# A change to a kernel

A Trainium2 kernel in raw Bass. Each change is traced through the code before it is run; then its result is given, and at the end why.

## The inputs

From the reference program:

~~~python
D_MODEL = 1024
BATCH = 1
SEQ = 256
DEPTH = 1
HEAD_DIM = 64
N_Q_HEADS = 8
N_KV_HEADS = 2
Q_PER_KV = N_Q_HEADS // N_KV_HEADS
ATTN_WIDTH = N_Q_HEADS * HEAD_DIM
KV_WIDTH = N_KV_HEADS * HEAD_DIM
WINDOW = 128
ATT_BLOCK = 128
CHUNK = 128
N_SG_GROUPS = 8
SG_GROUP_DIM = 64
SG_WIDTH = N_SG_GROUPS * SG_GROUP_DIM
SPLIT_SIZES = (ATTN_WIDTH, KV_WIDTH, KV_WIDTH, SG_WIDTH, SG_WIDTH, D_MODEL, D_MODEL)
IN_WIDTH = sum(SPLIT_SIZES)
SPLIT_POINTS = tuple(int(v) for v in np.cumsum(SPLIT_SIZES)[:-1])
N_EXPERTS = 32
TOP_K = 4
D_EXPERT = D_MODEL
SWIGLU_LIMIT = 7.0
SWIGLU_ALPHA = 1.702
MOE_BLOCK = 256
NORM_EPS = 1e-6
kernel_name = 'hybrid_gmlp_swa_sink_moe_block'
_drawn_inputs = setup_inputs
def setup_inputs(seed: int = 0) -> dict:
    key = jax.random.key(seed)
    ks = jax.random.split(key, 28)
    L, D, E, I = DEPTH, D_MODEL, N_EXPERTS, D_EXPERT
    nrm = lambda k, shape, s: jax.random.normal(k, shape, jnp.float32) * s
    gain = lambda k, shape: 1.0 + 0.05 * jax.random.normal(k, shape, jnp.float32)
    return {
        'x': nrm(ks[0], (BATCH, SEQ, D), 1.0),
        'c': nrm(ks[1], (BATCH, D), 1.0),
        'w_mod': nrm(ks[2], (L, D, 6 * D), D ** -0.5),
        'b_mod': nrm(ks[3], (L, 6 * D), 0.02),
        'g_pre_mix': gain(ks[4], (L, D)),
        'g_post_mix': gain(ks[5], (L, D)),
        'w_in': nrm(ks[6], (L, D, IN_WIDTH), D ** -0.5),
        'b_in': nrm(ks[7], (L, IN_WIDTH), 0.02),
        'attn_sinks': nrm(ks[8], (L, N_Q_HEADS), 0.5),
        'sg_ln_g': gain(ks[9], (L, SG_WIDTH)),
        'sg_ln_b': nrm(ks[10], (L, SG_WIDTH), 0.02),
        'sg_w': nrm(ks[11], (L, N_SG_GROUPS, CHUNK, CHUNK), CHUNK ** -0.5),
        'sg_b': gain(ks[12], (L, N_SG_GROUPS, CHUNK)),
        'w_br_attn': nrm(ks[13], (L, ATTN_WIDTH, D), ATTN_WIDTH ** -0.5),
        'w_br_sg': nrm(ks[14], (L, SG_WIDTH, D), SG_WIDTH ** -0.5),
        'w_out': nrm(ks[15], (L, D, D), D ** -0.5),
        'b_out': nrm(ks[16], (L, D), 0.02),
        'g_pre_ffn': gain(ks[17], (L, D)),
        'g_post_ffn': gain(ks[18], (L, D)),
        'w_router': nrm(ks[19], (L, D, E), D ** -0.5),
        'b_router': nrm(ks[20], (L, E), 0.01),
        'w_mlp1': nrm(ks[21], (L, E, D, 2 * I), D ** -0.5),
        'b_mlp1': nrm(ks[22], (L, E, 2 * I), 0.02),
        'w_mlp2': nrm(ks[23], (L, E, I, D), I ** -0.5),
        'b_mlp2': nrm(ks[24], (L, E, D), 0.02),
    }
def setup_inputs(seed=0):
    import zlib
    import numpy as np
    out = dict(_drawn_inputs(seed))
    spreads = {}
    factors = {'b_mlp1': 5.979, 'b_mlp2': 8.0}
    for name, (base, spread) in spreads.items():
        noise = np.random.default_rng([zlib.crc32(name.encode()), seed]).standard_normal(out[name].shape)
        drawn = base * np.exp(spread * noise) if base else spread * noise
        out[name] = __import__('jax').numpy.asarray(drawn.astype(out[name].dtype))
    for name, factor in factors.items():
        out[name] = (out[name] * factor).astype(out[name].dtype)
    return out
~~~

## The kernel

This version passes the check below. Parts that the changes do not touch are left out, as marked.

~~~python
from contextlib import ExitStack
import numpy as np
import concourse.bass as bass
import concourse.mybir as mybir
F32 = mybir.dt.float32
I32 = mybir.dt.int32
ACT = mybir.ActivationFunctionType
ALU = mybir.AluOpType
AX = mybir.AxisListType
P = 128
SEQ, D = 256, 1024
TT = SEQ // P
KT = D // P
HEADS, KV_HEADS, HD = 8, 2, 64
GROUPS, SGW = 8, 512
EXPERTS, TOP_K = 32, 4
BLK = 32
MAX_BLOCKS = SEQ // BLK
HALF = 512
NQ, QW = 4, D // 4
QUARTER = 32
ALPHA, LIMIT, EPS = 1.702, 7.0, 1e-6
SLOTS, PIECE = 6, KT * D
FRONT_SLOTS = 3
# ... lines 25 to 27 left out
MOD_EARLY, IN_PIECES, MOD_LATE = [0, 1], [2, 3, 4, 5], [6, 7, 8, 9]
BR_PIECE, OUT_PIECE, FRONT_PIECES = 10, 11, 12
V_C, V_GPREMIX, V_BQ, V_BK, V_BU, V_BG, V_ROWS = 0, 8, 16, 20, 21, 25, 41
def layer_program(nc, t, out):
    ctx = ExitStack()
    with ctx:
        def sb(name, shape, dt=F32):
            return ctx.enter_context(nc.sbuf_tensor(name, shape, dt))
        def sem(name):
            return ctx.enter_context(nc.semaphore(name))
        W = sb("weight_slots", [P, SLOTS, KT, D])
        h2 = sb("h2", [P, TT, D])
        ident = sb("ident", [P, P])
        slot_iota = sb("slot_iota", [P, SEQ])
# ... lines 42 to 47 stand in the diff
        bsel = sb("bsel", [P, 4, BLK])
        work_sb = sb("work_sb", [P, 7, QW])
        xg_rows, xgT, gbuf, sig, lbuf, actT, y_sb = (work_sb[:, i, :] for i in range(7))
# ... lines 51 to 57 stand in the diff
        lgT = work_flat[0:EXPERTS, 256:512]
        wr = work_flat[:, 512:768].rearrange("p (k e) -> p k e", k=KT)
        b2_sb = work_flat[0:EXPERTS, 768:1792]
        front = W[:, FRONT_SLOTS:SLOTS, :, :].rearrange("p s k n -> p (s k n)")
        place = [0]
        def fb(*dims):
            n = int(np.prod(dims))
            a = front[:, place[0]:place[0] + n]
            place[0] += n
            assert place[0] <= FRONT_SLOTS * PIECE, place[0]
            names = [f"d{i}" for i in range(len(dims))]
# ... lines 69 to 74 stand in the diff
        at = place[0] - 2 * TT * D
        pT = front[:, at:at + 24 * P].rearrange("p (i q) -> p i q", i=24)
        at = place[0]
        qT = fb(4, SEQ)
        kT, kT_swapped = fb(SEQ), fb(SEQ)
        v_tok = fb(TT, P)
        uT = fb(4, SEQ)
# ... lines 82 to 99 stand in the diff
        vec_rows = fb(P)
        vecT = fb(P)
        modT = fb(16)
        branch = fb(SEQ)
        f_small = fb(320)
# ... lines 105 to 112 left out
        csig, cact = fcols(KT), fcols(KT)
# ... lines 114 to 118 left out
        sinkp = fcols(2 * HEADS).rearrange("p (b h) -> p b h", b=2)
        stats = fcols(TT * 6).rearrange("p (t c) -> p t c", t=TT)
        mv = fcols(TT * 2).rearrange("p (t c) -> p t c", t=TT)
        ln_rstd = fcols(TT)
        sm = [0]
# ... lines 124 to 130 stand in the diff
        revidx = scols(EXPERTS)
        lg = scols(TT, EXPERTS)
        picked = scols(TT, EXPERTS)
        chosen = scols(TT, EXPERTS)
# ... lines 135 to 140 stand in the diff
        bigf = big.rearrange("p b n -> p (b n)")
        mod_ps = banks[:, 3, :]
        bank_g, bank_l, bank_y, bank_x = (banks[:, b, 0:QW] for b in range(4))
        turned_g = bank_g
        y_ps = bigf.rearrange("p (t n) -> p t n", t=TT)
        sums = big.rearrange("p q (t n) -> p q t n", t=TT)
        park = nc.dram_tensor("parked", (P, (TT + 1) * D), F32).ap()
        slot_full = [sem(f"slot_full_{s}") for s in range(SLOTS)]
        br_sg_full = sem("br_sg_full")
        distance_ready = sem("distance_ready")
        early_issued, rest_issued = sem("early_issued"), sem("rest_issued")
        x_in, vecs_in, bmod_in, sgw_in, cols_in = map(sem, (
            "x_in", "vecs_in", "bmod_in", "sgw_in", "cols_in"))
        consts_ready, masked_w = sem("consts_ready"), sem("masked_w")
        dve_step, act_step, pool_step = sem("dve_step"), sem("act_step"), sem("pool_step")
        sq_ready, xn_ready, xnT_full = sem("sq_ready"), sem("xn_ready"), sem("xnT_full")
        cact_ready, csig_ready = sem("cact_ready"), sem("csig_ready")
        k_swapped = sem("k_swapped")
        root_in, root_out = sem("root_in"), sem("root_out")
        mod_full, mod_ready = sem("mod_full"), sem("mod_ready")
        mod_evac, modT_full, late_in, lgT_full, lgT_ready = map(sem, (
            "mod_evac", "modT_full", "late_in", "lgT_full", "lgT_ready"))
        hT_dve, hT_act = sem("hT_dve"), sem("hT_act")
        z_full, z_evac = sem("z_full"), sem("z_evac")
        scores_full, logits_ready, probs_exp, probs_ready = map(sem, (
            "scores_full", "logits_ready", "probs_exp", "probs_ready"))
        negm_ready, sink_exp = sem("negm_ready"), sem("sink_exp")
        pT_full, pT_evac = sem("pT_full"), sem("pT_evac")
        att_full, att_evac = sem("att_full"), sem("att_evac")
        vsg_biased, vsg_gelu, vsg_ready, v_ready = map(sem, (
            "vsg_biased", "vsg_gelu", "vsg_ready", "v_ready"))
        mix_full, ysg_ready = sem("mix_full"), sem("ysg_ready")
        mod_rows_ready, rowb_full, rowb_evac = map(sem, (
            "mod_rows_ready", "rowb_full", "rowb_evac"))
        br_full, merged_ready = sem("br_full"), sem("merged_ready")
        y_full, y_biased, ysq_ready = sem("y_full"), sem("y_biased"), sem("ysq_ready")
        x1_ready, x1sq_ready, h2_ready = sem("x1_ready"), sem("x1sq_ready"), sem("h2_ready")
        h2T_full, h2T_evac = sem("h2T_full"), sem("h2T_evac")
        logits_full, lg_ready = sem("logits_full"), sem("lg_ready")
        negtop_ready, gexp_ready, chosen_ready = map(sem, (
            "negtop_ready", "gexp_ready", "chosen_ready"))
# ... lines 182 to 187 stand in the diff
                  "gl_ready", "act_ready"))
        xg_evac, xgT_ready, gm_ready, sig_ready, actT_ready, res_ready = map(sem, (
            "xg_evac", "xgT_ready", "gm_ready", "sig_ready", "actT_ready", "res_ready"))
        gather_full, xturn_full, gm_full, g_full, l_full, aturn_full, res_full, combined = map(
            sem, ("gather_full", "xturn_full", "gm_full", "g_full", "l_full", "aturn_full",
                  "res_full", "combined"))
        reloaded, fsq_ready, out_ready, out_done = map(sem, (
# ... lines 195 to 200 left out
        w1 = t["w_mlp1"].rearrange("l e (k p) n -> (l e) p k n", p=P)
        w2 = t["w_mlp2"].rearrange("l e (k p) n -> (l e) p k n", p=P)
        x_dram = t["x"].rearrange("b (t p) n -> p (b t) n", p=P)
        out_dram = out.rearrange("b (t p) n -> p (b t) n", p=P)
        IN_W = t["w_in"].shape[2]
        x1_back = W[:, 0, 0:TT, :]
# ... lines 207 to 214 stand in the diff
        block = ctx.enter_context(nc.Block())
        @block.sync
        def _(sp):
            for n in range(FRONT_PIECES):
# ... lines 219 to 225 left out
                if n in MOD_EARLY:
                    sp.dma_start(W[:, s], w_mod[:, :, n * D:(n + 1) * D]).then_inc(slot_full[s], 16)
                elif n in IN_PIECES:
                    a = (n - IN_PIECES[0]) * D
                    b = min(a + D, IN_W)
                    sp.dma_start(W[:, s, :, 0:b - a], w_in[:, :, a:b]).then_inc(slot_full[s], 16)
                elif n in MOD_LATE:
                    a = (n - MOD_LATE[0] + 2) * D
                    sp.dma_start(W[:, s], w_mod[:, :, a:a + D]).then_inc(slot_full[s], 16)
                elif n == BR_PIECE:
                    sp.dma_start(W[:, s, 0:4], w_br_attn).then_inc(slot_full[s], 16)
# ... lines 237 to 257 stand in the diff
            sp.dma_start(park[:, 0:TT * D], x_sb.rearrange("p t n -> p (t n)")).then_inc(parked, 16)
            sp.wait_ge(rowb_evac, 4)
# ... lines 260 to 275 stand in the diff
            sp.dma_start(W[:, 0, 0:TT + 1, :].rearrange("p k n -> p (k n)"),
                         park).then_inc(reloaded, 16)
            for m in range(TT):
                sp.wait_ge(out_ready, m + 1)
# ... lines 280 to 282 left out
        def _(pool):
            g = nc.gpsimd
            g.memset(ident[:], 0.0).then_inc(pool_step, 1)
# ... lines 286 to 303 left out
            pool.wait_ge(z_evac, 3)
            g.affine_select(out=wT, in_=wT, compare_op=ALU.is_ge, fill=0.0, base=0,
                            pattern=[[0, GROUPS], [1, P]], channel_multiplier=-1).then_inc(masked_w, 1)
            for done in (sel_ready, gsel_ready, bsel_ready):
                pool.sem_inc(done, 1)
            pool.wait_ge(table_ready, 1)
# ... lines 310 to 345 stand in the diff
            pool.sem_inc(pool_waits, 1)
            g.memset(sel[:], 0.0).then_inc(sel_ready, 1)
        @block.scalar
# ... lines 349 to 360 stand in the diff
                (V_BQ, 4, b_in[:, 0:512]), (V_BK, 1, b_in[:, 512:640]),
                (V_BU, 4, b_in[:, 768:1280]), (V_BG, 16, b_in[:, 1792:3840])]
# ... lines 363 to 368 stand in the diff
            act.dma_start(sg_rows, t["sg_w"].rearrange("l g t s -> t (l g) s")).then_inc(sgw_in, 16)
            for dst, src in ((bias_v, b_in[:, 640:768]), (bias_vsg, b_in[:, 1280:1792]),
                             (ln_g, t["sg_ln_g"]), (ln_b, t["sg_ln_b"]), (bias_out, t["b_out"]),
                             (bias_router, t["b_router"]), (sink8, t["attn_sinks"])):
                act.dma_start(dst, src.to_broadcast([P, src.shape[1]])).then_inc(cols_in, 16)
            for half in range(2):
                act.dma_start(sg_bias[half * HD:(half + 1) * HD],
                              t["sg_b"].rearrange("l (j h) t -> (l h) j t", h=2)[half:half + 1]
                              .to_broadcast([HD, 4, P])).then_inc(cols_in, 16)
# ... lines 378 to 380 left out
                          ).then_inc(cols_in, 16)
            spread_rows(mod_late[:, 0, :], b_mod[row4:2 * row4], late_in)
            spread_rows(mod_late[:, 1, :], b_mod[2 * row4:3 * row4], late_in)
            spread_rows(post_rows[:, 0, :], t["g_post_mix"][0], late_in)
# ... lines 385 to 390 stand in the diff
                             accum_out=sumsq[:, m:m + 1]).then_inc(sq_ready, 1)
            def root(n, dst):
# ... lines 393 to 407 stand in the diff
                   ).then_inc(mod_ready, 1)
            act.wait_ge(xnT_full, 1)
            act.wait_ge(mod_ready, 2)
            for k in range(KT // 2, KT):
# ... lines 412 to 417 stand in the diff
                if bias is None:
                    s.copy(dst, src).then_inc(z_evac, 1)
                else:
                    s.activation(dst, src, func, bias=bias).then_inc(z_evac, 1)
# ... lines 422 to 434 left out
            act.wait_ge(z_evac, 8)
            s.copy(kT_swapped[0:HD, :], kT[HD:P, :])
            s.copy(kT_swapped[HD:P, :], kT[0:HD, :]).then_inc(k_swapped, 1)
# ... lines 438 to 474 left out
            s.copy(hT.rearrange("p k s -> p (k s)"), bigf).then_inc(h2T_evac, 1)
            act.wait_ge(lgT_full, 1)
            s.copy(lgT, banks[0:EXPERTS, 0, 0:SEQ]).then_inc(lgT_ready, 1)
# ... lines 478 to 482 left out
            s.copy(gT.rearrange("p t q -> p (t q)"),
                   banks[0:EXPERTS, 3, 0:SEQ]).then_inc(gT_ready, 1)
            for done in (xg_evac, xgT_ready, sig_ready, actT_ready):
                act.sem_inc(done, 1)
            act.wait_ge(table_ready, 1)
            blk = act.alloc_register("act_block")
            act.reg_mov(blk, 1)
            def gathered(count, read):
                act.wait_ge(gather_full, count)
                act.wait_ge(xturn_full, read)
                s.copy(xg_rows, bank_x).then_inc(xg_evac, 1)
                act.wait_ge(xturn_full, count)
# ... lines 495 to 519 stand in the diff
            for m in range(TT):
                s.activation(fsq_scratch[:, m, :].rearrange("p (q n) -> p q n", q=NQ),
                             sums[:, :, m, :], ACT.Square,
                             accum_out=sumsq_f[:, m:m + 1]).then_inc(fsq_ready, 1)
            root(6, rstd_f)
        @block.vector
        def _(dve):
            v = nc.vector
            steps = [0]
            def link(ins):
                steps[0] += 1
                ins.then_inc(dve_step, 1)
                dve.wait_ge(dve_step, steps[0])
            roots = [0]
            def rstd_of(dst, sq, n):
                link(v.tensor_scalar(dst, sq, 1.0 / n, EPS, ALU.mult, ALU.add))
# ... lines 536 to 550 stand in the diff
                                   in1=vecT[:, V_GPREMIX:V_GPREMIX + KT],
                                   op0=ALU.add, op1=ALU.mult).then_inc(mod_ready, 1)
            dve.wait_ge(mod_ready, 2)
            dve.wait_ge(xnT_full, 1)
# ... lines 555 to 560 left out
            dve.wait_ge(z_evac, 9)
            v.tensor_tensor(v_tok, v_tok, bias_v.unsqueeze(1).to_broadcast([P, TT, P]),
                            ALU.add).then_inc(v_ready, 1)
            def logits(b, L, src, dist_b):
# ... lines 565 to 573 left out
                v.tensor_scalar(negm[:, b, :], mx[:, b, :], -0.125, None,
                                ALU.mult).then_inc(negm_ready, 1)
# ... lines 576 to 579 left out
            def probs(b, L, width):
# ... lines 581 to 584 left out
                v.tensor_tensor(L, L, den[:, b, :].unsqueeze(2).to_broadcast([P, HEADS, width]),
                                ALU.mult).then_inc(probs_ready, 1)
            dve.wait_ge(consts_ready, 2)
            logits(0, L1, bigf.rearrange("p (h k) -> p h k", h=HEADS), dist)
            dve.wait_ge(z_evac, 15)
            for m in range(TT):
                v.tensor_tensor(v_sg[:, m, :], v_sg[:, m, :], bias_vsg,
                                ALU.add).then_inc(vsg_biased, 1)
# ... lines 593 to 598 left out
            for m in range(TT):
# ... lines 600 to 602 left out
                v.tensor_tensor(v_sg[:, m, :], v_sg[:, m, :], ln_b, ALU.add).then_inc(vsg_ready, 1)
            probs(0, L1, 2 * P)
            probs(1, L0, P)
            dve.wait_ge(mix_full, 1)
            link(v.tensor_tensor(
                ysgT.rearrange("p j (b q) -> p j b q", b=2),
# ... lines 609 to 615 stand in the diff
            dve.sem_inc(mod_evac, 1)
            v.tensor_tensor(mod_late[lo, 0, :], mod_late[lo, 0, :], post_rows[lo, 0, :],
                            ALU.mult).then_inc(mod_rows_ready, 1)
            dve.wait_ge(mod_full, 6)
# ... lines 620 to 622 left out
            v.tensor_tensor(mod_late[hi, 1, :], mod_late[hi, 1, :], post_rows[hi, 1, :],
                            ALU.mult).then_inc(mod_rows_ready, 1)
            for n in range(KT):
                dve.wait_ge(br_full, n + 1)
                if n:
                    dve.wait_ge(merged_ready, n)
                src = banks[:, n % 3, :]
                v.tensor_tensor(mT[:, n, :], src[:, 0:SEQ], gate_sig[:, n, :],
                                ALU.mult).then_inc(dve_step, 1)
                v.tensor_tensor(branch, src[:, SEQ:2 * SEQ], gate_sig[:, 8 + n, :],
                                ALU.mult).then_inc(dve_step, 1)
                steps[0] += 2
                dve.wait_ge(dve_step, steps[0])
                v.tensor_tensor(mT[:, n, :], mT[:, n, :], branch, ALU.add).then_inc(merged_ready, 1)
# ... lines 637 to 684 left out
            dve.sem_inc(chosen_ready, 1)
# ... lines 686 to 689 left out
            v.tensor_tensor(gates[:], gates[:], gsum.unsqueeze(2).to_broadcast(wide),
                            ALU.mult).then_inc(gates_ready, 1)
            dve.wait_ge(pos_full, 1)
            pos_ps = banks[:, 2, 0:3 * EXPERTS].rearrange("p (t e) -> p t e", t=3)
            link(v.tensor_scalar(posx[:], pos_ps[:, 0:TT, :], UNROUTED, None, ALU.add))
            link(v.scalar_tensor_tensor(out=posx[:], in0=chosen, scalar=-UNROUTED, in1=posx[:],
                                        op0=ALU.mult, op1=ALU.add))
            link(v.tensor_scalar(blocks_f, pos_ps[:, 2, :], BLK + 0.5, 1.0, ALU.is_gt, ALU.add))
            for j in range(2, MAX_BLOCKS):
# ... lines 699 to 705 stand in the diff
            for done in (g_ready, l_ready, gl_ready, act_ready):
                dve.sem_inc(done, 1)
# ... lines 708 to 732 stand in the diff
            for m in range(TT):
                link(v.scalar_tensor_tensor(
                    out=y_out[:, m, :].rearrange("p (q n) -> p q n", q=NQ), in0=sums[:, :, m, :],
                    scalar=rstd_f[:, m:m + 1], in1=row_back.rearrange("p (q n) -> p q n", q=NQ),
                    op0=ALU.mult, op1=ALU.mult))
                v.tensor_tensor(y_out[:, m, :], y_out[:, m, :], x1_back[:, m, :],
                                ALU.add).then_inc(out_ready, 1)
        @block.tensor
        def _(pe):
            mm, tr = nc.tensor.matmul, nc.tensor.transpose
            def piece_in(n):
                pe.wait_ge(slot_full[n % FRONT_SLOTS], 16 * (n // FRONT_SLOTS + 1))
                return W[:, n % FRONT_SLOTS]
            pe.wait_ge(consts_ready, 1)
# ... lines 747 to 764 stand in the diff
                    for h in range(2):
                        at = (2 * (i % 2) + h) * QUARTER
                        last = mm(mod_ps[at:at + QUARTER, :],
                                  cact[:, k:k + 1].to_broadcast([P, QUARTER]),
                                  w[:, k, h * HALF:(h + 1) * HALF], start=(k == 0),
# ... lines 770 to 781 stand in the diff
                pe.wait_ge(z_evac, r - 2)
                return banks[:, r % 3, :]
            def z_transposed(r, w, cols):
                b = z_bank(r)
# ... lines 786 to 788 left out
                last.then_inc(z_full, 1)
# ... lines 790 to 798 left out
            last.then_inc(z_full, 1)
            for j in range(2):
                z_transposed(9 + j, w, slice(768 + j * P, 768 + (j + 1) * P))
            def scores(b, width):
                pe.wait_ge(z_evac, 8)
                pe.wait_ge(k_swapped, 1)
                q = slice(P, 2 * P) if b == 0 else slice(0, P)
                for h in range(HEADS):
                    part = slice((h % 2) * HD, (h % 2 + 1) * HD)
                    keys = kT if h % 2 == h // 4 else kT_swapped
                    at = ((h % 2) * 4 + h // 2) * width
# ... lines 810 to 850 left out
            for h in range(HEADS):
                vh = slice((h // 4) * HD, (h // 4 + 1) * HD)
                rows_h = slice((h % 2) * HD, (h % 2 + 1) * HD)
                at = 1024 + (h // 2) * SEQ
# ... lines 855 to 861 left out
            for g in range(GROUPS):
                rows_g = slice((g % 2) * HD, (g % 2 + 1) * HD)
                for m in range(TT):
                    at = (g // 2) * SEQ + m * P
# ... lines 866 to 944 left out
            blk = pe.alloc_register("pe_block")
# ... lines 946 to 964 left out
            def layer(bank, w, turned, bias_row, full):
# ... lines 966 to 969 left out
                for k in range(KT):
                    at = (k % 2) * P + (k // 2) * BLK
# ... lines 972 to 975 left out
            def expert_block(base, full):
                prev = pe.snap(blk)
                this = pe.snap(prev + 1)
                following = pe.snap(prev + 2)
                pe.wait_ge(gm_ready, prev)
                pe.wait_ge(bsel_ready, this)
                pe.wait_ge(xgT_ready, this)
                pe.wait_ge(slot_full[base], full)
                layer(bank_g, W[:, base], xgT, 0, g_full)
                pe.wait_ge(sel_ready, following)
                gather()
                pe.wait_ge(actT_ready, prev)
                pe.wait_ge(slot_full[base + 1], full)
                layer(bank_l, W[:, base + 1], xgT, 2, l_full)
                pe.wait_ge(res_ready, prev)
# ... lines 991 to 993 left out
                pe.wait_ge(g_ready, this)
                pe.wait_ge(gsel_ready, this)
# ... lines 996 to 998 left out
                last.then_inc(gm_full, 1)
                pe.wait_ge(act_ready, this)
                turn(bank_l, lbuf, aturn_full)
                pe.wait_ge(actT_ready, this)
                pe.wait_ge(xgT_ready, following)
                pe.wait_ge(slot_full[base + 2], full)
                layer(bank_y, W[:, base + 2], actT, None, res_full)
                pe.reg_add(blk, blk, 1)
            pe.wait_ge(sel_ready, 2)
# ... lines 1008 to 1014 stand in the diff
                    first = FRONT_PIECES // FRONT_SLOTS + 1 if half == 0 else 1
# ... lines 1016 to 1021 stand in the diff
            combine(True)
_INS = ["x", "c", "w_mod", "b_mod", "g_pre_mix", "g_post_mix", "w_in", "b_in", "attn_sinks",
        "sg_ln_g", "sg_ln_b", "sg_w", "sg_b", "w_br_attn", "w_br_sg", "w_out", "b_out",
        "g_pre_ffn", "g_post_ffn", "w_router", "b_router", "w_mlp1", "b_mlp1", "w_mlp2", "b_mlp2"]
# ... lines 1026 to 1038 left out
~~~

## The check

Each version is built for the chip and then run in the instruction-level simulator with its race detector on. The run must end, and the outputs must be finite and agree with the reference within bounds. A version can fail by a data race, a semaphore race, a deadlock, NaN or inf, wrong values, a read of memory that it has not written, or a refusal by the build. The simulator fills memory that was never written with NaN and refuses most reads of bytes that still belong to an earlier tile.

## Change 1, to the kernel above

~~~diff
--- before.py
+++ after.py
@@ -42,6 +42,7 @@
         b1q = sb("b1q", [P, HALF])
         posx = sb("posx", [P, TT, EXPERTS])
         gates = sb("gates", [P, TT, EXPERTS])
+        order = sb("order", [P, EXPERTS], I32)
         nblk = sb("nblk", [P, EXPERTS], I32)
         sel = sb("sel", [P, TT, BLK])
         gsel = sb("gsel", [P, TT, NQ, BLK])
@@ -51,7 +52,7 @@
         gm = sb("gm", [P, TT, P])
         mod_late = sb("mod_late", [P, 2, HALF])
         post_rows = sb("post_rows", [P, 2, HALF])
-        small = sb("small", [P, 384])
+        small = sb("small", [P, 456])
         work_flat = work_sb[:].rearrange("p a b -> p (a b)")
         U, ones = work_flat[:, 0:P], work_flat[:, P:2 * P]
         gT = work_flat[0:EXPERTS, 256:512].rearrange("p (t q) -> p t q", t=TT)
@@ -69,6 +70,12 @@
             return a if len(dims) == 1 else a.rearrange(
                 f"p ({' '.join(names)}) -> p {' '.join(names)}",
                 **{n: d for n, d in zip(names, dims)})
+        gate_sig = fb(16, SEQ)
+        yattT, ysgT = fb(4, SEQ), fb(4, SEQ)
+        sg_rows = front[:, 4096:4096 + GROUPS * P].rearrange("p (g s) -> p g s", g=GROUPS)
+        L0 = fb(HEADS, P)
+        ln_g, ln_b = fb(SGW), fb(SGW)
+        assert place[0] == PIECE
         x_sb = fb(TT, D)
         hT = fb(KT, SEQ)
         xn = fb(TT, D)
@@ -82,18 +89,12 @@
         v_sg = fb(TT, SGW)
         wT = fb(GROUPS, P)
         rows = front[:, at:at + 4 * D].rearrange("p (r n) -> p r n", r=4)
-        gate_sig = fb(16, SEQ)
-        at = place[0]
         L1 = fb(HEADS, 2 * P)
-        L0 = fb(HEADS, P)
+        at = place[0] - KT * SEQ
         mT = front[:, at:at + KT * SEQ].rearrange("p (k s) -> p k s", k=KT)
         mod_early = front[:, at:at + HALF]
-        at = place[0]
-        yattT = fb(4, SEQ)
-        ysgT = fb(4, SEQ)
-        sg_rows = front[:, at:at + GROUPS * P].rearrange("p (g s) -> p g s", g=GROUPS)
         dist = fb(2 * P)
-        ln_g, ln_b, bias_vsg = fb(SGW), fb(SGW), fb(SGW)
+        bias_vsg = fb(SGW)
         bias_v = fb(P)
         bias_out = fb(D)
         sg_bias = fb(4, P)
@@ -124,7 +125,7 @@
         def scols(*dims):
             n = int(np.prod(dims))
             sm[0] += n
-            assert sm[0] <= 384
+            assert sm[0] <= 456
             a = small[:, sm[0] - n:sm[0]]
             return a if len(dims) == 1 else a.rearrange("p (a b) -> p a b", a=dims[0])
         bias_router = scols(EXPERTS)
@@ -135,6 +136,7 @@
         work = scols(TT, EXPERTS)
         top, negtop, rank, gsum = scols(TT), scols(TT), scols(TT), scols(TT)
         blocks_f = scols(EXPERTS)
+        key, place_f, flip = scols(EXPERTS - 2), scols(EXPERTS - 2), scols(EXPERTS - 2)
         sumsq_f, rstd_f = scols(TT), scols(TT)
         banks = ctx.enter_context(nc.psum_tensor("banks", [P, 8, 512], F32))
         big = banks[:, 4:8, :]
@@ -182,6 +184,7 @@
         pos_full, gates_ready, gT_full, gT_ready = map(sem, (
             "pos_full", "gates_ready", "gT_full", "gT_ready"))
         b2_used = sem("b2_used")
+        order_ready = sem("order_ready")
         table_ready, front_done, parked = sem("table_ready"), sem("front_done"), sem("parked")
         sel_ready, gsel_ready, bsel_ready, pool_waits, g_ready, l_ready, gl_ready, act_ready = map(
             sem, ("sel_ready", "gsel_ready", "bsel_ready", "pool_waits", "g_ready", "l_ready",
@@ -207,8 +210,7 @@
         row_back = W[:, 0, TT, :]
         y_out = W[:, 1, 0:TT, :]
         fsq_scratch = W[:, 1, TT:2 * TT, :]
-        sq_scratch = gate_sig.rearrange("p g s -> p (g s)")[:, 0:TT * D].rearrange(
-            "p (t n) -> p t n", t=TT)
+        sq_scratch = hT.rearrange("p k s -> p (k s)").rearrange("p (t n) -> p t n", t=TT)
         piece_done = [(mod_full, 1), (mod_full, 2), (z_full, 11), (z_full, 17), (z_full, 25),
                       (z_full, 31), (mod_full, 3), (mod_full, 4), (mod_full, 5), (mod_full, 6),
                       (br_full, KT), (y_full, 2 * TT)]
@@ -237,21 +239,20 @@
                     sp.dma_start(W[:, s, 4:8], w_br_sg).then_inc(br_sg_full, 16)
                 else:
                     sp.dma_start(W[:, s], w_out).then_inc(slot_full[s], 16)
-            def load(e, half, used, value):
+            def load(e, half, value):
                 s = 3 * half
-                if used is not None:
-                    sp.wait_ge(g_full, value)
+                sp.wait_ge(g_full, value)
                 sp.dma_start(W[:, s], w1[e, :, :, 0:D]).then_inc(slot_full[s], 16)
-                if used is not None:
-                    sp.wait_ge(l_full, value)
+                sp.wait_ge(l_full, value)
                 sp.dma_start(W[:, s + 1], w1[e, :, :, D:2 * D]).then_inc(slot_full[s + 1], 16)
-                if used is not None:
-                    sp.wait_ge(res_full, value)
+                sp.wait_ge(res_full, value)
                 sp.dma_start(W[:, s + 2], w2[e]).then_inc(slot_full[s + 2], 16)
             sp.wait_ge(*piece_done[FRONT_PIECES - 3])
             sp.dma_start(W[:, 0], w1[0, :, :, 0:D]).then_inc(slot_full[0], 16)
             sp.wait_ge(*piece_done[FRONT_PIECES - 2])
             sp.dma_start(W[:, 1], w1[0, :, :, D:2 * D]).then_inc(slot_full[1], 16)
+            sp.wait_ge(merged_ready, KT)
+            sp.dma_start(W[:, 3], w1[1, :, :, 0:D]).then_inc(slot_full[3], 16)
             sp.wait_ge(*piece_done[FRONT_PIECES - 1])
             sp.dma_start(W[:, 2], w2[0]).then_inc(slot_full[2], 16)
             sp.wait_ge(x1_ready, TT)
@@ -260,16 +261,19 @@
             sp.dma_start(park[:, TT * D:(TT + 1) * D], rows[:, 3, :]).then_inc(parked, 16)
             sp.wait_ge(parked, 32)
             sp.wait_ge(front_done, 1)
-            load(1, 1, None, None)
-            sp.wait_ge(table_ready, 1)
+            sp.dma_start(W[:, 4], w1[1, :, :, D:2 * D]).then_inc(slot_full[4], 16)
+            sp.dma_start(W[:, 5], w2[1]).then_inc(slot_full[5], 16)
+            sp.wait_ge(order_ready, 1)
             used = sp.alloc_register("blocks_used")
             sp.reg_mov(used, 1)
             with sp.Fori(1, EXPERTS // 2) as i:
                 for half in range(2):
                     n = sp.value_load(nblk[0:1, bass.ds(2 * i - 2 + half, 1)],
                                       min_val=1, max_val=MAX_BLOCKS)
+                    e = sp.value_load(order[0:1, bass.ds(2 * i + half, 1)],
+                                      min_val=2, max_val=EXPERTS - 1)
                     sp.reg_add(used, used, n)
-                    load(2 * i + half, half, used, sp.snap(used))
+                    load(e, half, sp.snap(used))
             n = sp.value_load(nblk[0:1, EXPERTS - 2:EXPERTS - 1], min_val=1, max_val=MAX_BLOCKS)
             sp.reg_add(used, used, n)
             sp.wait_ge(g_full, sp.snap(used))
@@ -310,36 +314,42 @@
             pool.wait_ge(gates_ready, 1)
             blk = pool.alloc_register("pool_block")
             pool.reg_mov(blk, 1)
-            with pool.Fori(0, EXPERTS) as e:
-                n = pool.value_load(nblk[0:1, bass.ds(e, 1)], min_val=1, max_val=MAX_BLOCKS)
-                with pool.Fori(0, n) as c:
-                    prev = pool.snap(blk)
-                    this = pool.snap(prev + 1)
-                    pool.wait_ge(gather_full, prev)
-                    pool.wait_ge(gsel_ready, prev)
-                    pool.sem_inc(pool_waits, 1)
-                    for m in range(TT):
-                        last = g.tensor_tensor(
-                            sel[:, m, :], slot_iota[:, bass.ds(c * BLK, BLK)],
-                            posx[:, m, bass.ds(e, 1)].to_broadcast([P, BLK]), ALU.subtract)
-                    last.then_inc(distance_ready, 1)
-                    pool.wait_ge(distance_ready, prev)
-                    pool.sem_inc(pool_waits, 1)
-                    g.tensor_scalar(sel[:], sel[:], 0.0, None, ALU.is_equal).then_inc(sel_ready, 1)
-                    pool.wait_ge(gm_full, prev)
-                    pool.wait_ge(sel_ready, this)
-                    pool.sem_inc(pool_waits, 1)
-                    for m in range(TT):
-                        last = g.tensor_tensor(
-                            gsel[:, m], sel[:, m:m + 1, :].to_broadcast([P, NQ, BLK]),
-                            gates[:, m, bass.ds(e, 1)].unsqueeze(2).to_broadcast([P, NQ, BLK]),
-                            ALU.mult)
-                    last.then_inc(gsel_ready, 1)
-                    pool.wait_ge(l_full, prev)
-                    pool.sem_inc(pool_waits, 1)
-                    g.tensor_copy(bsel[:], ident[:, bass.ds(4 * e, 4)].unsqueeze(2)
-                                  .to_broadcast([P, 4, BLK])).then_inc(bsel_ready, 1)
-                    pool.reg_add(blk, blk, 1)
+            def turns(first, end):
+                with pool.Fori(first, end) as i:
+                    e = pool.value_load(order[0:1, bass.ds(i, 1)], min_val=0,
+                                        max_val=EXPERTS - 1)
+                    n = pool.value_load(nblk[0:1, bass.ds(i, 1)], min_val=1, max_val=MAX_BLOCKS)
+                    with pool.Fori(0, n) as c:
+                        prev = pool.snap(blk)
+                        this = pool.snap(prev + 1)
+                        pool.wait_ge(gather_full, prev)
+                        pool.wait_ge(gsel_ready, prev)
+                        pool.sem_inc(pool_waits, 1)
+                        for m in range(TT):
+                            last = g.tensor_tensor(
+                                sel[:, m, :], slot_iota[:, bass.ds(c * BLK, BLK)],
+                                posx[:, m, bass.ds(e, 1)].to_broadcast([P, BLK]), ALU.subtract)
+                        last.then_inc(distance_ready, 1)
+                        pool.wait_ge(distance_ready, prev)
+                        pool.sem_inc(pool_waits, 1)
+                        g.tensor_scalar(sel[:], sel[:], 0.0, None, ALU.is_equal).then_inc(sel_ready, 1)
+                        pool.wait_ge(gm_full, prev)
+                        pool.wait_ge(sel_ready, this)
+                        pool.sem_inc(pool_waits, 1)
+                        for m in range(TT):
+                            last = g.tensor_tensor(
+                                gsel[:, m], sel[:, m:m + 1, :].to_broadcast([P, NQ, BLK]),
+                                gates[:, m, bass.ds(e, 1)].unsqueeze(2).to_broadcast([P, NQ, BLK]),
+                                ALU.mult)
+                        last.then_inc(gsel_ready, 1)
+                        pool.wait_ge(l_full, prev)
+                        pool.sem_inc(pool_waits, 1)
+                        g.tensor_copy(bsel[:], ident[:, bass.ds(4 * e, 4)].unsqueeze(2)
+                                      .to_broadcast([P, 4, BLK])).then_inc(bsel_ready, 1)
+                        pool.reg_add(blk, blk, 1)
+            turns(0, 2)
+            pool.wait_ge(order_ready, 1)
+            turns(2, EXPERTS)
             total = pool.snap(blk)
             pool.wait_ge(gather_full, total)
             pool.wait_ge(gsel_ready, total)
@@ -349,12 +359,9 @@
         def _(act):
             s = nc.scalar
             def spread_rows(dst, src, done):
-                for r in range(src.shape[0] // HALF):
-                    act.dma_start(dst[r * QUARTER:(r + 1) * QUARTER, :],
-                                  src[r * HALF:(r + 1) * HALF].unsqueeze(0).to_broadcast(
-                                      [QUARTER, HALF])).then_inc(done, 16)
-            for m in range(TT):
-                act.dma_start(x_sb[:, m, :], x_dram[:, m, :]).then_inc(x_in, 16)
+                act.dma_start(dst[0:src.shape[0] // HALF * QUARTER],
+                              src.rearrange("(r n) -> r n", n=HALF).unsqueeze(1).to_broadcast(
+                                  [src.shape[0] // HALF, QUARTER, HALF])).then_inc(done, 16)
             b_in = t["b_in"]
             vec_loads = [
                 (V_C, 8, t["c"]), (V_GPREMIX, 8, t["g_pre_mix"]),
@@ -363,6 +370,8 @@
             for r, n, v in vec_loads:
                 act.dma_start(vec_rows[r:r + n, :], v.rearrange("a (r c) -> (a r) c", c=P)
                               ).then_inc(vecs_in, 16)
+            for m in range(TT):
+                act.dma_start(x_sb[:, m, :], x_dram[:, m, :]).then_inc(x_in, 16)
             b_mod, row4 = t["b_mod"][0], 4 * HALF
             spread_rows(mod_early, b_mod[0:row4], bmod_in)
             act.sem_inc(early_issued, 1)
@@ -385,6 +394,10 @@
             spread_rows(post_rows[0:2 * QUARTER, 1, :], t["g_pre_ffn"][0], late_in)
             spread_rows(post_rows[2 * QUARTER:P, 1, :], t["g_post_ffn"][0], late_in)
             act.sem_inc(rest_issued, 1)
+            act.wait_ge(z_full, 1)
+            s.copy(vecT[:, 0:V_ROWS], banks[:, 0, 0:V_ROWS]).then_inc(z_evac, 1)
+            act.wait_ge(z_evac, 1)
+            s.activation(csig, vecT[:, V_C:V_C + KT], ACT.Sigmoid).then_inc(csig_ready, 1)
             for m in range(TT):
                 act.wait_ge(x_in, 16 * TT)
                 s.activation(xn[:, m, :], x_sb[:, m, :], ACT.Square,
@@ -393,15 +406,6 @@
                 act.wait_ge(root_in, n + 1)
                 s.activation(dst, dst, ACT.Sqrt).then_inc(root_out, 1)
             root(0, rstd)
-            act.wait_ge(z_full, 1)
-            s.copy(vecT[:, 0:V_ROWS], banks[:, 0, 0:V_ROWS]).then_inc(z_evac, 1)
-            act.wait_ge(z_evac, 1)
-            s.activation(csig, vecT[:, V_C:V_C + KT], ACT.Sigmoid).then_inc(csig_ready, 1)
-            for half in range(2):
-                act.wait_ge(z_full, 2 + half)
-                s.copy(wT[:, 4 * half:4 * half + 4, :],
-                       banks[:, 1 + half, :].rearrange("p (g t) -> p g t", g=4)
-                       ).then_inc(z_evac, 1)
             act.wait_ge(modT_full, 1)
             s.copy(modT.rearrange("p (r j) -> p r j", r=4),
                    mod_ps.rearrange("p (j r q) -> p r j q", j=4, r=4)[:, :, :, 0]
@@ -412,6 +416,11 @@
                 last = s.activation(hT[:, k, :], bigf[:, k * SEQ:(k + 1) * SEQ], ACT.Identity,
                                     bias=modT[:, k:k + 1], scale=A1[:, k:k + 1])
             last.then_inc(hT_act, 1)
+            for half in range(2):
+                act.wait_ge(z_full, 2 + half)
+                s.copy(wT[:, 4 * half:4 * half + 4, :],
+                       banks[:, 1 + half, :].rearrange("p (g t) -> p g t", g=4)
+                       ).then_inc(z_evac, 1)
             def z_tile(r, dst, width, func, bias):
                 act.wait_ge(z_full, r + 1)
                 src = banks[:, r % 3, 0:width]
@@ -495,25 +504,29 @@
                 act.wait_ge(l_full, read)
                 s.copy(xgT, bank_y).then_inc(xgT_ready, 1)
             gathered(2, 1)
-            with act.Fori(0, EXPERTS) as e:
-                n = act.value_load(nblk[0:1, bass.ds(e, 1)], min_val=1, max_val=MAX_BLOCKS)
-                with act.Fori(0, n) as _c:
-                    prev = act.snap(blk)
-                    this = act.snap(prev + 1)
-                    act.wait_ge(g_ready, this)
-                    act.wait_ge(act_ready, prev)
-                    s.activation(sig, gbuf, ACT.Sigmoid, scale=ALPHA).then_inc(sig_ready, 1)
-                    gathered(act.snap(prev + 2), this)
-                    act.wait_ge(gm_full, this)
-                    act.wait_ge(combined, this)
-                    s.copy(gm[:].rearrange("p t q -> p (t q)"), turned_g).then_inc(gm_ready, 1)
-                    act.wait_ge(aturn_full, this)
-                    act.wait_ge(res_full, prev)
-                    s.copy(actT, bank_l).then_inc(actT_ready, 1)
-                    act.wait_ge(res_full, this)
-                    act.wait_ge(combined, this)
-                    s.copy(y_sb, bank_y).then_inc(res_ready, 1)
-                    act.reg_add(blk, blk, 1)
+            def turns(first, end):
+                with act.Fori(first, end) as i:
+                    n = act.value_load(nblk[0:1, bass.ds(i, 1)], min_val=1, max_val=MAX_BLOCKS)
+                    with act.Fori(0, n) as _c:
+                        prev = act.snap(blk)
+                        this = act.snap(prev + 1)
+                        act.wait_ge(g_ready, this)
+                        act.wait_ge(act_ready, prev)
+                        s.activation(sig, gbuf, ACT.Sigmoid, scale=ALPHA).then_inc(sig_ready, 1)
+                        gathered(act.snap(prev + 2), this)
+                        act.wait_ge(gm_full, this)
+                        act.wait_ge(combined, this)
+                        s.copy(gm[:].rearrange("p t q -> p (t q)"), turned_g).then_inc(gm_ready, 1)
+                        act.wait_ge(aturn_full, this)
+                        act.wait_ge(res_full, prev)
+                        s.copy(actT, bank_l).then_inc(actT_ready, 1)
+                        act.wait_ge(res_full, this)
+                        act.wait_ge(combined, this)
+                        s.copy(y_sb, bank_y).then_inc(res_ready, 1)
+                        act.reg_add(blk, blk, 1)
+            turns(0, 2)
+            act.wait_ge(order_ready, 1)
+            turns(2, EXPERTS)
             total = act.snap(blk)
             act.wait_ge(combined, total + 1)
             act.wait_ge(reloaded, 16)
@@ -536,15 +549,15 @@
                 v.reciprocal(dst, dst).then_inc(root_in, 1)
                 roots[0] += 1
                 dve.wait_ge(root_out, roots[0])
+            dve.wait_ge(csig_ready, 1)
+            v.tensor_tensor(cact, vecT[:, V_C:V_C + KT], csig, ALU.mult).then_inc(cact_ready, 1)
             dve.wait_ge(sq_ready, TT)
             rstd_of(rstd, sumsq, D)
             for m in range(TT):
                 v.tensor_scalar(xn[:, m, :], x_sb[:, m, :], rstd[:, m:m + 1], None,
                                 ALU.mult).then_inc(xn_ready, 1)
-            dve.wait_ge(csig_ready, 1)
-            v.tensor_tensor(cact, vecT[:, V_C:V_C + KT], csig, ALU.mult).then_inc(cact_ready, 1)
             dve.wait_ge(mod_full, 2)
-            dve.wait_ge(bmod_in, 16 * 4)
+            dve.wait_ge(bmod_in, 16)
             v.tensor_tensor(mod_early, mod_early, mod_ps, ALU.add).then_inc(mod_evac, 1)
             dve.wait_ge(mod_ready, 1)
             v.scalar_tensor_tensor(out=A1, in0=modT[:, 8:16], scalar=1.0,
@@ -609,7 +622,7 @@
                 bigf[:, 0:1024].rearrange("p (j b q) -> p j b q", j=4, b=2),
                 sg_bias.unsqueeze(2).to_broadcast([P, 4, 2, P]), ALU.add))
             v.tensor_tensor(ysgT, ysgT, uT, ALU.mult).then_inc(ysg_ready, 1)
-            dve.wait_ge(late_in, 16 * 14)
+            dve.wait_ge(late_in, 16 * 5)
             lo, hi = slice(0, P // 2), slice(P // 2, P)
             dve.wait_ge(mod_full, 4)
             link(v.tensor_tensor(mod_late[:, 0, :], mod_late[:, 0, :], mod_ps, ALU.add))
@@ -699,7 +712,30 @@
                 link(v.scalar_tensor_tensor(out=blocks_f, in0=pos_ps[:, 2, :],
                                             scalar=BLK * j + 0.5, in1=blocks_f,
                                             op0=ALU.is_gt, op1=ALU.add))
-            v.tensor_copy(nblk[:], blocks_f).then_inc(table_ready, 1)
+            link(v.scalar_tensor_tensor(out=key, in0=pos_ps[:, 2, 2:EXPERTS], scalar=float(EXPERTS),
+                                        in1=revidx[:, 2:EXPERTS], op0=ALU.mult, op1=ALU.add))
+            v.tensor_copy(nblk[:, 0:2], blocks_f[:, 0:2])
+            v.tensor_copy(order[:, 0:2], slot_iota[:, 0:2]).then_inc(table_ready, 1)
+            R = EXPERTS - 2
+            square = [P, R, R]
+            grid = post_rows[:].rearrange("p i n -> p (i n)")[:, 0:R * R].rearrange(
+                "p (a b) -> p a b", a=R)
+            link(v.tensor_tensor(grid, key.unsqueeze(1).to_broadcast(square),
+                                 key.unsqueeze(2).to_broadcast(square), ALU.is_gt))
+            link(v.tensor_reduce(place_f, grid, AX.X, ALU.add))
+            link(v.tensor_scalar(flip, place_f, -4.0, 2.0 * R - 1.0, ALU.mult, ALU.add))
+            link(v.scalar_tensor_tensor(out=flip, in0=place_f, scalar=R / 2 - 0.5, in1=flip,
+                                        op0=ALU.is_gt, op1=ALU.mult))
+            link(v.scalar_tensor_tensor(out=place_f, in0=place_f, scalar=2.0, in1=flip,
+                                        op0=ALU.mult, op1=ALU.add))
+            for table, values in ((order, slot_iota[:, 2:EXPERTS]), (nblk, blocks_f[:, 2:EXPERTS])):
+                link(v.tensor_tensor(grid, slot_iota[:, 0:R].unsqueeze(2).to_broadcast(square),
+                                     place_f.unsqueeze(1).to_broadcast(square), ALU.is_equal))
+                link(v.tensor_tensor(grid, grid, values.unsqueeze(1).to_broadcast(square),
+                                     ALU.mult))
+                link(v.tensor_reduce(key, grid, AX.X, ALU.add))
+                link(v.tensor_copy(table[:, 2:EXPERTS], key))
+            dve.sem_inc(order_ready, 1)
             dve.wait_ge(b2_used, 1)
             v.memset(y_sb, 0.0).then_inc(res_ready, 1)
             v.memset(gm[:], 0.0).then_inc(gm_ready, 1)
@@ -708,25 +744,29 @@
             dve.wait_ge(table_ready, 1)
             blk = dve.alloc_register("dve_block")
             dve.reg_mov(blk, 1)
-            with dve.Fori(0, EXPERTS) as e:
-                n = dve.value_load(nblk[0:1, bass.ds(e, 1)], min_val=1, max_val=MAX_BLOCKS)
-                with dve.Fori(0, n) as _c:
-                    prev = dve.snap(blk)
-                    this = dve.snap(prev + 1)
-                    dve.wait_ge(g_full, this)
-                    v.tensor_scalar(gbuf, bank_g, LIMIT, None, ALU.min).then_inc(g_ready, 1)
-                    dve.wait_ge(l_full, this)
-                    dve.wait_ge(act_ready, prev)
-                    v.tensor_scalar(lbuf, bank_l, LIMIT, -LIMIT, ALU.min,
-                                    ALU.max).then_inc(l_ready, 1)
-                    dve.wait_ge(l_ready, this)
-                    dve.wait_ge(g_ready, this)
-                    v.scalar_tensor_tensor(out=lbuf, in0=lbuf, scalar=1.0, in1=gbuf, op0=ALU.add,
-                                           op1=ALU.mult).then_inc(gl_ready, 1)
-                    dve.wait_ge(gl_ready, this)
-                    dve.wait_ge(sig_ready, this)
-                    v.tensor_tensor(lbuf, lbuf, sig, ALU.mult).then_inc(act_ready, 1)
-                    dve.reg_add(blk, blk, 1)
+            def turns(first, end):
+                with dve.Fori(first, end) as i:
+                    n = dve.value_load(nblk[0:1, bass.ds(i, 1)], min_val=1, max_val=MAX_BLOCKS)
+                    with dve.Fori(0, n) as _c:
+                        prev = dve.snap(blk)
+                        this = dve.snap(prev + 1)
+                        dve.wait_ge(g_full, this)
+                        v.tensor_scalar(gbuf, bank_g, LIMIT, None, ALU.min).then_inc(g_ready, 1)
+                        dve.wait_ge(l_full, this)
+                        dve.wait_ge(act_ready, prev)
+                        v.tensor_scalar(lbuf, bank_l, LIMIT, -LIMIT, ALU.min,
+                                        ALU.max).then_inc(l_ready, 1)
+                        dve.wait_ge(l_ready, this)
+                        dve.wait_ge(g_ready, this)
+                        v.scalar_tensor_tensor(out=lbuf, in0=lbuf, scalar=1.0, in1=gbuf, op0=ALU.add,
+                                               op1=ALU.mult).then_inc(gl_ready, 1)
+                        dve.wait_ge(gl_ready, this)
+                        dve.wait_ge(sig_ready, this)
+                        v.tensor_tensor(lbuf, lbuf, sig, ALU.mult).then_inc(act_ready, 1)
+                        dve.reg_add(blk, blk, 1)
+            turns(0, 2)
+            dve.wait_ge(order_ready, 1)
+            turns(2, EXPERTS)
             dve.wait_ge(fsq_ready, TT)
             rstd_of(rstd_f, sumsq_f, D)
             dve.wait_ge(reloaded, 16)
@@ -747,18 +787,6 @@
             pe.wait_ge(vecs_in, 16 * 6)
             tr(banks[:, 0, 0:V_ROWS], vec_rows[0:V_ROWS, :],
                ident[0:V_ROWS, 0:V_ROWS]).then_inc(z_full, 1)
-            pe.wait_ge(sgw_in, 16)
-            for half in range(2):
-                for g in range(4):
-                    last = tr(banks[:, 1 + half, g * P:(g + 1) * P],
-                              sg_rows[:, 4 * half + g, :], ident[:])
-                last.then_inc(z_full, 1)
-            pe.wait_ge(xn_ready, TT)
-            for k in range(KT):
-                for m in range(TT):
-                    last = tr(bigf[:, k * SEQ + m * P:k * SEQ + (m + 1) * P],
-                              xn[:, m, k * P:(k + 1) * P], ident[:])
-            last.then_inc(xnT_full, 1)
             def modulation(i, n):
                 w = piece_in(n)
                 for k in range(KT):
@@ -770,12 +798,24 @@
                                   stop=(k == KT - 1))
                 last.then_inc(mod_full, 1)
             pe.wait_ge(cact_ready, 1)
-            for n in MOD_EARLY:
-                modulation(n, n)
+            modulation(0, MOD_EARLY[0])
+            pe.wait_ge(xn_ready, TT)
+            for k in range(KT):
+                for m in range(TT):
+                    last = tr(bigf[:, k * SEQ + m * P:k * SEQ + (m + 1) * P],
+                              xn[:, m, k * P:(k + 1) * P], ident[:])
+            last.then_inc(xnT_full, 1)
+            modulation(1, MOD_EARLY[1])
             pe.wait_ge(mod_evac, 1)
             for j in range(4):
                 last = tr(mod_ps[:, j * P:(j + 1) * P], mod_early[:, j * P:(j + 1) * P], ident[:])
             last.then_inc(modT_full, 1)
+            pe.wait_ge(sgw_in, 16)
+            for half in range(2):
+                for g in range(4):
+                    last = tr(banks[:, 1 + half, g * P:(g + 1) * P],
+                              sg_rows[:, 4 * half + g, :], ident[:])
+                last.then_inc(z_full, 1)
             pe.wait_ge(hT_dve, 1)
             pe.wait_ge(hT_act, 1)
             def z_bank(r):
@@ -1008,7 +1048,7 @@
             gather()
             pe.wait_ge(xg_evac, 2)
             turn(bank_y, xg_rows, xturn_full)
-            with pe.Fori(0, EXPERTS // 2) as i:
+            def turns(i):
                 for half in range(2):
                     n = pe.value_load(nblk[0:1, bass.ds(2 * i + half, 1)], min_val=1,
                                       max_val=MAX_BLOCKS)
@@ -1016,6 +1056,10 @@
                     full = pe.snap(16 * i + 16 * first)
                     with pe.Fori(0, n) as _c:
                         expert_block(3 * half, full)
+            turns(0)
+            pe.wait_ge(order_ready, 1)
+            with pe.Fori(1, EXPERTS // 2) as i:
+                turns(i)
             total = pe.snap(blk)
             pe.wait_ge(gm_ready, total)
             pe.wait_ge(res_ready, total)
~~~

### Trace

1. Hunks in order.
- New `order` I32 tile; `small` 384→456.
- Front layout: `gate_sig`, `yattT`, `ysgT`, `L0`, `ln_g`, `ln_b` move to the head; `sg_rows` at 4096; `mT`/`mod_early` over `L1`.
- `scols` limit 456; `key`, `place_f`, `flip`; semaphore `order_ready`.
- `sq_scratch` moves from `gate_sig` to `hT`.
- SP: `load` always waits; `W[:, 3]` is loaded after `merged_ready`, `W[:, 4]` and `W[:, 5]` after `front_done`; expert number from `order`.
- Pool, ACT, DVE and PE loops split into turns 0-1, then `order_ready`, then the rest; Pool reads `e` from `order`.
- `spread_rows` becomes one DMA; `x` loads issue after the vectors; `bmod_in` 64→16, `late_in` 224→80.
- ACT, DVE and PE prologues reordered: `vecT`/`csig` first, `sg_w` transposes last.
- DVE computes `order` and a permuted `nblk`, using `post_rows` as `grid`.

2. Front layout. 16·256=4096; `yattT` and `ysgT` 1024 each; `L0` 8·128=1024; two `SGW` 1024. The sum is 8192 = `PIECE`, so the assert holds and these fill slot 3 exactly. The overall total is unchanged since the same tiles are only moved. `mT` at `place[0] - KT * SEQ` = the start of `L1` (2048 floats), as before. `sg_rows` covers 4096..5120, exactly `yattT`.

3. Can `yattT` be written before `sg_rows` is read, now that the transposes are late? The `sg_rows` transposes precede all z and attention matmuls on PE, and `yattT` is evacuated only after attention matmuls, which complete after them. Closed.

4. Early `W[:, 3]` load: does anyone still use slot 3? `sp.wait_ge(merged_ready, KT)`, 8. The eighth add follows the DVE wait on both `gate_sig` multiplies, which follow `br_full` 8, hence the PE reads of `yattT`/`ysgT`. `L0` was read by the `pT` transposes earlier on PE; `ln_g`/`ln_b` by DVE before `vsg_ready`. The only later user was `sq_scratch`, and it has moved away. The load is safe for every printed reader.

5. `sq_scratch` in `hT`: 2048 floats in 2048. `hT` is also under `pT`. The squares of y come after `y_full`, behind all z and attention matmuls; `hT` is next written by `s.copy(hT...)` after the h2 transposes, which need `h2_ready`, itself after the squares. Whether an unseen line parks y there is left out; no printed line does.

6. Prologue deadlock? ACT: `z_full` 1, `vecT`, `csig`, squares, root. DVE: `csig_ready`, `cact`, then `sq_ready` 2, root, `xn`. PE: `cact_ready`, modulation 0, `xn_ready` 2, transposes, modulation 1, `mod_evac`, modT, sg transposes (`z_full` 2, 3). DVE needs `mod_full` 2: given. ACT takes `modT_full`, `xnT_full`, writes `hT`, then evacuates `z_full` 2, 3. PE's `z_bank(3)` needs `z_evac` 1 and uses bank 0. Each wait has its producer ahead of it. Banks: vec 0, sg 1 and 2, mod 3, xn 4-7; none shared. The two modulation halves write separate quadrants of bank 3 and the intervening transposes touch other banks.

7. DMA counts. Old late total: 4+4+2+2+2=14; new: five calls, 80. Early: one call, 16. Both agree. Shapes: destination `[128, 512]`, source `[4, 32, 512]`. Element order matches: partition r·32+q takes row r. The extent agrees but the rank differs. The Trainium skill (DMA page) speaks of each side's own slowest dimension and of the engine count dividing both, so unlike dims are not illegal for the engine; whether the builder demands equal rank is not shown. For g rows, `dst[0:64]` takes `[2, 32, 512]`. This remains a residual risk.

8. Columns in `small`: 32+32+64+64+64+64+8+32+90+4=454 ≤ 456. SBUF bytes: W 196608, h2 8192, ident 512, slot_iota 1024, b1q 2048, posx 256, gates 256, order 128, nblk 128, sel 256, gsel 1024, bsel 512, work 7168, gm 1024, mod_late 4096, post_rows 4096, small 1824: 229152. The Trainium skill's SBUF page gives 224 KiB active = 229376, and the total is 224 bytes below that. The earlier total, 228736, already exceeded the 208 KiB left after DMA scratch and yet builds, so that reserve is not taken here. It fits by the page's figure, tightly.

9. Order arithmetic. `key` = 32·count + `revidx`, at most about 8224, exact in fp32, distinct. `grid[a][b]` = key[b] > key[a]; the sum over b is the rank 0..29. flip = 59−4·rank, applied for rank > 14.5. Rank 0→0, 14→28, 15→30−1=29, 16→32−5=27, 29→58−57=1. This is a permutation of 0..29. `grid[a][b]` = (a == place[b])·value[b], summed over b, gives position a's value. `key` is overwritten only after its last use as a key; each op is linked. 900 ≤ 1024 floats of `post_rows`, whose last printed readers are earlier DVE multiplies with `late_in` complete. `key`'s op has one PSUM input and one SBUF input, legal.

10. Is `slot_iota` zero-based? Its fill is left out. `c * BLK` slices against `posx` do not settle it, since U may be inclusive. A base of 1 would break `order[:, 0:2]`. Unseen. Its first DVE read is ordered after Pool's constants: `mix_full` follows `masked_w`, issued later on Pool, if the fill stands in the Pool constants block.

11. Table races. `table_ready` rides on the `order[:, 0:2]` copy; the preceding `nblk[:, 0:2]` copy has no increment. The VectorE queue is strict FIFO with a pipeline flush between ops per the skill, so the later completion covers the earlier write. During turns 0-1 the others read columns 0 and 1 while DVE writes 2:32: disjoint bytes. `pos_ps` in bank 2 is last read by `key`, linked before `table_ready`, and `bank_y` is written only after `sel_ready` 2, behind `table_ready`.

12. Loop split. Turn 1's last block on PE waits `sel_ready` for the next block; Pool supplies it after `order_ready`, which DVE raises before its own block loop with no PE dependency. No cycle. Positions: SP at i=1, half 0 adds nblk[0] and loads order[2] into slot 0, after `g_full` 1+nblk[0]; at i=15, half 1, nblk[29] and order[31]. PE expects 16·i+80 for slots 0-2 and 16·i+16 for slots 3-5: slot 3 turn 0 =16, given by the new early load. The final nblk[30] is positional too. Pool takes `posx`, `gates`, `ident` by expert `e`; PE uses only slots and `bsel`. Consistent.

13. `turns(0)` on PE passes a Python int, so `pe.snap(16 * 0 + 16 * first)` snaps a plain 80 or 16. Whether the builder accepts it is not shown.

14. Weighing: no race, cycle or wrong value follows from printed lines. The riskiest new access is the `W[:, 3]` load over front data, closed by `sp.wait_ge(merged_ready, KT)`. Remaining doubts are builder matters (rank mismatch, int snap, a total only 224 bytes below the page's figure) and the unseen iota base. The forecast is a pass.

Verdict before the run: it passes the check (chance of passing: 75 in 100).

### Result

The version passed the check.

## Why change 1 passed

A near version failed with a data race:

~~~text
PsumBankConflict: PSUM bank conflict (core 0): PE WRITE(banks) and the earlier DVE READ(banks) both use PSUM bank 2, partitions 0-31, and nothing orders them: the earlier instruction is DVE instruction #154 and engine PE is only synchronized with DVE instructions through #153.
[cut]
~~~

From that version to this one:

~~~diff
--- before.py
+++ after.py
@@ -713,4 +713,6 @@
                                             scalar=BLK * j + 0.5, in1=blocks_f,
                                             op0=ALU.is_gt, op1=ALU.add))
+            link(v.scalar_tensor_tensor(out=key, in0=pos_ps[:, 2, 2:EXPERTS], scalar=float(EXPERTS),
+                                        in1=revidx[:, 2:EXPERTS], op0=ALU.mult, op1=ALU.add))
             v.tensor_copy(nblk[:, 0:2], blocks_f[:, 0:2])
             v.tensor_copy(order[:, 0:2], slot_iota[:, 0:2]).then_inc(table_ready, 1)
@@ -719,6 +721,4 @@
             grid = post_rows[:].rearrange("p i n -> p (i n)")[:, 0:R * R].rearrange(
                 "p (a b) -> p a b", a=R)
-            link(v.scalar_tensor_tensor(out=key, in0=pos_ps[:, 2, 2:EXPERTS], scalar=float(EXPERTS),
-                                        in1=revidx[:, 2:EXPERTS], op0=ALU.mult, op1=ALU.add))
             link(v.tensor_tensor(grid, key.unsqueeze(1).to_broadcast(square),
                                  key.unsqueeze(2).to_broadcast(square), ALU.is_gt))
~~~

The easiest place to break is PSUM bank 2. `pos_ps = banks[:, 2, 0:3 * EXPERTS]` lies in the bank that also holds `bank_y`. Once `table_ready` rises, Pool can build `sel`. PE then gathers after `pe.wait_ge(sel_ready, 2)` and runs `turn(bank_y, xg_rows, xturn_full)` over bank 2, without waiting for `order_ready`.

The new sort needs one more read of that bank: `key` from `pos_ps[:, 2, 2:EXPERTS]`. Here it is wrapped in `link(...)` and issued before the `order[:, 0:2]` copy that carries `.then_inc(table_ready, 1)`. The rest of the sort touches only SBUF, so it may overlap PE's first gathers and the turn into `bank_y`. PE's first expert block still waits in `pe.wait_ge(gm_ready, prev)` for the `gm` memset that DVE issues after the sort.

The near version issued `key` after that copy. Its message has PE writing bank 2 while synchronized with DVE only through #153, and the unordered DVE read is #154. Likely #153 is the copy carrying `table_ready`, #154 the `key` read, and the write the turn into `bank_y`. The message names no line.

The deciding rule comes from the message, and the PSUM page agrees: two engines on one bank and quadrant must be ordered, whatever the addresses. That page gives `PSUM_COLLISION` and wrong data on a chip; not run there.

The trace in hindsight. Step 11 decided it: "`pos_ps` in bank 2 is last read by `key`, linked before `table_ready`".

Step 11's inference, "with a pipeline flush between ops per the skill, so the later completion covers the earlier write", holds by the strict FIFO queue that it names, not by the flush. The VectorE page says that flush is not a data-visibility fence. The simulator accepted the `nblk[:, 0:2]` copy without its own increment; the chip is not run.

The pass settles, for the build and simulator, the differing ranks in `spread_rows` (step 7), that 229152 bytes fit (step 8), the snap of a plain integer (step 13) and the zero base of `slot_iota` (step 10). Steps 5 and 10 rested partly on left-out lines. Step 14 ranked the `W[:, 3]` load as riskiest; the near run broke at bank 2.

To carry over. When a table is published in two parts so that other engines start sooner, list every PSUM read or write still issued after the first semaphore and check whether the released engines read or write that bank and quadrant. Such a read has to finish before the first increment, or before another semaphore that the released engine waits on ahead of its write.
